# A change to a kernel

A Trainium2 kernel in Tile. Each change is traced through the code before it is run; then its result is given, and at the end why.

## The inputs

From the reference program:

~~~python
D_MODEL = 1024
BATCH = 1
SEQ = 256
DEPTH = 2
HEAD_DIM = 64
A_HEADS = 8
IDX_HEADS = 4
IDX_DIM = 64
TOPK_MAX = 256
B_HEADS = 4
B_VDIM = 2 * HEAD_DIM
D_A = A_HEADS * HEAD_DIM
D_B = B_HEADS * B_VDIM
FFN_HIDDEN = -(-8 * D_MODEL // (3 * 256)) * 256
ROPE_THETA = 10000.0
EPS = 1e-6
DENSE_Q_BLOCK = 128
SPARSE_Q_BLOCK = 32
POS_OFFSET_MAX = 4096
IN_WIDTHS = (D_A, D_A, D_A,
             IDX_HEADS * IDX_DIM, IDX_DIM, IDX_HEADS,
             B_HEADS * 2 * HEAD_DIM, B_HEADS * 2 * HEAD_DIM, D_B,
             2 * D_MODEL)
D_IN = sum(IN_WIDTHS)
kernel_name = "hybrid_dsa_diffattn_gated_swiglu"
_drawn_inputs = setup_inputs
def setup_inputs(seed: int = 0) -> dict:
    key = jax.random.key(seed)
    ks = jax.random.split(key, 20)
    f32 = jnp.float32
    def dense(k, shape, fan_in):
        return jax.random.normal(k, shape, f32) * (fan_in ** -0.5)
    def gain(k, shape):
        return 1.0 + 0.02 * jax.random.normal(k, shape, f32)
    x = jax.random.normal(ks[0], (BATCH, SEQ, D_MODEL), f32)
    offset = jax.random.randint(ks[1], (BATCH, 1), 0, POS_OFFSET_MAX, dtype=jnp.int32)
    positions = (offset + jnp.arange(SEQ, dtype=jnp.int32)[None, :]).astype(jnp.int32)
    return {
        "x": x,
        "positions": positions,
        "attn_norm": gain(ks[2], (DEPTH, D_MODEL)),
        "w_in": dense(ks[3], (DEPTH, D_MODEL, D_IN), D_MODEL),
        "gate_bias": 0.1 * jax.random.normal(ks[4], (DEPTH, 2 * D_MODEL), f32),
        "a_q_norm": gain(ks[5], (DEPTH, HEAD_DIM)),
        "a_k_norm": gain(ks[6], (DEPTH, HEAD_DIM)),
        "idx_k_norm": gain(ks[7], (DEPTH, IDX_DIM)),
        "b_q_norm": gain(ks[8], (DEPTH, HEAD_DIM)),
        "b_k_norm": gain(ks[9], (DEPTH, HEAD_DIM)),
        "diff_lambda": 0.1 * jax.random.normal(ks[10], (DEPTH, 4, HEAD_DIM), f32),
        "b_subln": gain(ks[11], (DEPTH, B_VDIM)),
        "w_up_a": dense(ks[12], (DEPTH, D_A, D_MODEL), D_A),
        "w_up_b": dense(ks[13], (DEPTH, D_B, D_MODEL), D_B),
        "w_out": dense(ks[14], (DEPTH, D_MODEL, D_MODEL), D_MODEL),
        "ffn_norm": gain(ks[15], (DEPTH, D_MODEL)),
        "w_ffn_in": dense(ks[16], (DEPTH, D_MODEL, 2 * FFN_HIDDEN), D_MODEL),
        "w_ffn_out": dense(ks[17], (DEPTH, FFN_HIDDEN, D_MODEL), FFN_HIDDEN),
    }
def setup_inputs(seed=0):
    import zlib
    import numpy as np
    out = dict(_drawn_inputs(seed))
    spreads = {}
    factors = {'a_q_norm': 8.0,
     'a_k_norm': 8.0,
     'idx_k_norm': 3.534,
     'b_q_norm': 3.821,
     'b_k_norm': 3.76,
     'b_subln': 3.839}
    for name, (base, spread) in spreads.items():
        noise = np.random.default_rng([zlib.crc32(name.encode()), seed]).standard_normal(out[name].shape)
        drawn = base * np.exp(spread * noise) if base else spread * noise
        out[name] = __import__('jax').numpy.asarray(drawn.astype(out[name].dtype))
    for name, factor in factors.items():
        out[name] = (out[name] * factor).astype(out[name].dtype)
    return out
~~~

## The kernel

This version passes the check below.

~~~python
import math
from contextlib import ExitStack
import numpy as np
import concourse.bass as bass
import concourse.tile as tile
from concourse import mybir
from concourse._compat import with_exitstack
F32 = mybir.dt.float32
F32R = mybir.dt.float32r
I32 = mybir.dt.int32
AF = mybir.ActivationFunctionType
ALU = mybir.AluOpType
AX = mybir.AxisListType
PSUM = bass.MemoryType.PSUM
P = 128
S = 256
D = 1024
DEPTH = 2
NT = S // P
FF = 2816
NFO = FF // 256
TAIL = 3
EPS = 1e-6
TOPK = S // 4
NEG = -1.0e30
MARK = -3.0e38
CUT = -1.0e37
A_Q, A_K, A_V = 0, 512, 1024
IDX = 1536
IDXW = 256 + 64 + 4
B_Q, B_K, B_V = IDX + IDXW, IDX + IDXW + 512, IDX + IDXW + 1024
GATE = IDX + IDXW + 1536
LAM_INIT = [0.8 - 0.6 * math.exp(-0.3 * l) for l in range(DEPTH)]
KIND = {"aq": 0, "ak": 1, "ik": 2, "bq": 3, "bk": 4}
DIST = 0
RING = 4
RAWS = 8
PARTS = 1
T2K = 17
BEHIND = -150
STEPS_A = (3, 5, 6, 9, 10, 12)
STEPS_B = (2, 3, 4, 6, 7, 8)
A_AT, B_AT = (1, 7), (1, 3)
QK_T, IX_T, SC_AT = 4, 4, 1
WARM = 4
MT_AT, FI_AT = 3, 3
WO = ((0, 0, 0), (0, 1, 0), (0, 0, 1), (1, 0, 0), (1, 1, 0), (0, 1, 1), (1, 0, 1), (1, 1, 1))
BLOCKS = ("ak", "gA0", "aq", "av", "bk", "gA1", "bq", "bv", "gB0", "uA", "gB1", "uB")
def unit_order():
    o = [("ix", 0), ("ix", 1)]
    def blk(n):
        o.extend([(n, 0), (n, 1)])
    for n in BLOCKS:
        blk(n)
    o.extend([("wo", i) for i in range(4)])
    for s in range(NFO):
        blk(f"fi{s}")
        if 0 < s <= NFO - TAIL:
            o.append(("fo", s - 1))
    o.extend([("fo", s) for s in range(NFO - TAIL, NFO)])
    return o
ORDER = unit_order()
PACKED = [u for u in ORDER if u[0] != "ix"]
@with_exitstack
def tile_trunk(ctx, tc, x, positions, wpk, widx, gnorm, gbias, gqk, dlam, subln, const, invf, out):
    nc = tc.nc
    cp = ctx.enter_context(tc.tile_pool(name="cp", bufs=1))
    wp = ctx.enter_context(tc.tile_pool(name="wp", bufs=1))
    pp = ctx.enter_context(tc.tile_pool(name="pp", bufs=1))
    tp = ctx.enter_context(tc.tile_pool(name="tp", bufs=2))
    sp = ctx.enter_context(tc.tile_pool(name="sp", bufs=6))
    ps = ctx.enter_context(tc.tile_pool(name="ps", bufs=4, space=PSUM))
    def small(w, name, tag=None, bufs=6):
        return sp.tile([P, w], F32, name=name, tag=tag or f"s{w}", bufs=bufs)
    def t2k(shape, name, dt=F32):
        return tp.tile(shape, dt, name=name, tag="t2k", bufs=T2K)
    def b8(shape, name, dt=F32):
        return pp.tile(shape, dt, name=name, tag="b8", bufs=5)
    def bank(name):
        return ps.tile([P, 512], F32, name=name, tag="ps", bufs=8)
    seq, uidx = [], {}
    for l in range(DEPTH):
        n = 0
        for nm in ORDER:
            uidx[(l,) + nm] = len(seq)
            if nm[0] == "ix":
                seq.append((widx[l, nm[1]], 4 * IDXW))
            else:
                seq.append((wpk[l, n], 2048))
                n += 1
    ready, split = [], [0]
    def split_half(prio=0):
        i, j = divmod(split[0], 2)
        split[0] += 1
        src, w = seq[i]
        c = slice(j * (w // 2), (j + 1) * (w // 2))
        with tc.high_priority(offset=prio):
            if j == 0:
                ready.append([wp.tile([P, 2048], F32R, name=f"w{h}{i}", tag="w" + h, bufs=RING) for h in "hl"])
            hi, lo = ready[i]
            raw = wp.tile([P, 1024], F32, name=f"raw{i}{j}", tag="raw", bufs=RAWS)[:, :w // 2]
            nc.sync.dma_start(raw, src[:, c])
            n = w // 2 // PARTS
            for k in range(PARTS):
                c = slice(j * (w // 2) + k * n, j * (w // 2) + (k + 1) * n)
                piece = raw[:, k * n:(k + 1) * n]
                nc.scalar.activation(hi[:, c], piece, AF.Copy)
                nc.vector.tensor_tensor(lo[:, c], piece, hi[:, c].bitcast(F32), ALU.subtract)
    def ensure(k):
        while split[0] < 2 * min(k + 1, len(seq)):
            split_half(BEHIND)
    def unit(l, name, i, kc, w):
        u = uidx[(l, name, i)]
        ensure(u + DIST)
        return [a[:, :kc * w].rearrange("p (a b) -> p a b", a=kc) for a in ready[u]]
    clock = {"q": 0, "n": 0}
    pend = []
    def later(d, fn):
        clock["n"] += 1
        pend.append((clock["q"] + d, clock["n"], fn))
    def tick():
        clock["q"] += 1
        while True:
            due = sorted([p for p in pend if p[0] <= clock["q"]], key=lambda p: p[:2])
            if not due:
                return
            pend.remove(due[0])
            due[0][2]()
    def thread(steps, start):
        for i, s in steps:
            later(start + i, s)
    def drain():
        while pend:
            tick()
    def mm3(acc, stat, mov, first, last):
        (sh, sl), (mh, ml) = stat, mov
        nc.tensor.matmul(acc, lhsT=sh, rhs=mh, start=first, stop=False)
        nc.tensor.matmul(acc, lhsT=sh, rhs=ml, start=False, stop=False)
        nc.tensor.matmul(acc, lhsT=sl, rhs=mh, start=False, stop=last)
    def tok(xT, kc, t):
        return [a[:, kc, t * P:(t + 1) * P] for a in xT]
    def transposes(b, src, chunks):
        for j, c in enumerate(chunks):
            nc.tensor.transpose(b[:, j * P:(j + 1) * P], src[:, c * P:(c + 1) * P], ident)
    xs = [cp.tile([P, D], F32, name=f"x{t}") for t in range(NT)]
    for c in range(2):
        nc.sync.dma_start(xs[0][:, 512 * c:512 * c + 512], x[0, :P, 512 * c:512 * c + 512])
    cst = cp.tile([P, 3 * P], F32, name="cst")
    ident, cb = cst[:, :P], cst[:, P:3 * P]
    mhalf = cp.tile([P, 8], F32, name="mhalf")
    nc.gpsimd.memset(mhalf, -0.5)
    def row(src, r, c, name):
        a = t2k([P, 512], name)
        nc.sync.dma_start(a, src[r:r + 1, 512 * c:512 * c + 512].to_broadcast([P, 512]))
        return a
    def gain_row(r, name):
        return [row(gnorm, r, c, f"{name}{c}") for c in range(2)]
    junk = cp.tile([P, 512], F32, name="junk")
    def rsqrt(dst, src, n):
        w = dst.shape[-1]
        nc.gpsimd.tensor_scalar(dst, src, 1.0 / n, EPS, ALU.mult, ALU.add)
        nc.gpsimd.tensor_tensor(dst, dst, mhalf[:, :w], ALU.pow)
    def hilo(dh, dl_, src):
        nc.scalar.activation(dh, src, AF.Copy)
        nc.vector.tensor_tensor(dl_, src, dh.bitcast(F32), ALU.subtract)
    def heads(v, n):
        return v.rearrange("p (h d) -> p h d", h=n)
    def halves(v):
        return v.rearrange("p h (two d) -> p h two d", two=2)
    def new_norm(name, g):
        return {"h": {}, "g": g, "name": name, "ss": {},
                "T": (b8([P, 8, S], name + "Th", F32R), b8([P, 8, S], name + "Tl", F32R))}
    def norm_half(N, t, c):
        if t not in N["ss"]:
            N["ss"][t] = small(2, f"{N['name']}ss{t}")
        cs = slice(512 * c, 512 * c + 512)
        nc.scalar.activation(junk, xs[t][:, cs], AF.Square, accum_out=N["ss"][t][:, c:c + 1])
    def norm_sum(N, t):
        N["r", t] = r = small(1, f"{N['name']}r{t}")
        ss = N["ss"][t]
        nc.gpsimd.tensor_tensor(r, ss[:, 0:1], ss[:, 1:2], ALU.add)
        rsqrt(r, r, D)
    def norm_scale(N, t):
        r = N["r", t]
        for c in range(2):
            cs = slice(512 * c, 512 * c + 512)
            N["h"][t, c] = t2k([P, 512], f"{N['name']}h{t}{c}")
            nc.vector.scalar_tensor_tensor(N["h"][t, c], xs[t][:, cs], r, N["g"][c], ALU.mult, ALU.mult)
    def norm_T(N, t):
        for g in range(2):
            b = bank(f"{N['name']}T{t}{g}")
            transposes(b, N["h"][t, g], range(4))
            hilo(*[a[:, 4 * g:4 * g + 4, t * P:(t + 1) * P] for a in N["T"]], heads(b, 4))
    def consts_in(l):
        gq = t2k([P, 512], f"gq{l}")[:, :320].rearrange("p (a b) -> p a b", a=5)
        nc.sync.dma_start(gq, gqk[l:l + 1, :].to_broadcast([P, 320]).rearrange("p (a b) -> p a b", a=5))
        sb = cp.tile([P, 1], F32, name=f"sb{l}")
        nc.sync.dma_start(sb, subln[l:l + 1, :].rearrange("o p -> p o"))
        dl = t2k([P, 512], f"dl{l}")
        nc.sync.dma_start(dl[:, :256], dlam[l:l + 1, :].to_broadcast([P, 256]))
        return gq, dl, sb
    with tc.manual_schedule(engines={mybir.EngineType.DVE, mybir.EngineType.Activation}):
        idle = t2k([P, 512], "idle")
        nc.vector.memset(idle, 0.0)
        warm = bank("warm")
        for _ in range(WARM):
            nc.tensor.matmul(warm, lhsT=idle[:, :P], rhs=idle, start=True, stop=True)
        posi = cp.tile([P, NT], I32, name="posi")
        nc.scalar.dma_start(posi, positions.rearrange("o (t p) -> p (o t)", p=P))
        ivf = cp.tile([P, 32], F32, name="ivf")
        nc.scalar.dma_start(ivf, invf.to_broadcast([P, 32]))
        nc.gpsimd.dma_start(ident, const[:, :P])
        nc.gpsimd.dma_start(cb, const[:, P:])
        NA = new_norm("a0", gain_row(0, "ga0"))
        for c in range(2):
            norm_half(NA, 0, c)
        norm_sum(NA, 0)
        C1 = 6.28125
        C2 = 0.00193023681640625
        C3 = 2.0 * math.pi - C1 - C2
        MAGIC = 12582912.0
        posf = cp.tile([P, NT], F32, name="posf")
        nc.vector.tensor_copy(posf, posi)
        rr = t2k([P, 512], "angle")
        ang, k, r = rr[:, :128], rr[:, 128:256], rr[:, 256:384]
        for t in range(NT):
            nc.vector.tensor_scalar(ang[:, 64 * t:64 * t + 32], ivf, posf[:, t:t + 1], None, ALU.mult)
            nc.vector.tensor_copy(ang[:, 64 * t + 32:64 * t + 64], ang[:, 64 * t:64 * t + 32])
        kv = k.rearrange("p (t two d) -> p two t d", t=NT, two=2)
        av = ang.rearrange("p (t two d) -> p two t d", t=NT, two=2)
        for j, turn in ((0, 0.25), (1, 0.0)):
            nc.vector.tensor_scalar(kv[:, j], av[:, j], 1.0 / (2.0 * math.pi), turn, ALU.mult, ALU.add)
        nc.vector.tensor_scalar(k, k, MAGIC, None, ALU.add)
        nc.vector.tensor_scalar(k, k, MAGIC, None, ALU.subtract)
        nc.vector.scalar_tensor_tensor(r, k, -C1, ang, ALU.mult, ALU.add)
        nc.vector.scalar_tensor_tensor(r, k, -C2, r, ALU.mult, ALU.add)
        nc.vector.scalar_tensor_tensor(r, k, -C3, r, ALU.mult, ALU.add)
        rv = r.rearrange("p (t two d) -> p two t d", t=NT, two=2)
        nc.vector.tensor_scalar(rv[:, 0], rv[:, 0], math.pi / 2, None, ALU.add)
        nc.vector.tensor_scalar(r, r, 3.1415925, -3.1415925, ALU.min, ALU.max)
        pl = cp.tile([P, NT, 2, 64], F32, name="plain")
        nc.scalar.activation(pl[:, :, :, 32:], r.rearrange("p (t two d) -> p t two d", t=NT, two=2), AF.Sin)
        nc.gpsimd.tensor_copy(pl[:, :, 0, :32], pl[:, :, 0, 32:])
        nc.gpsimd.tensor_scalar(pl[:, :, 1, :32], pl[:, :, 1, 32:], -1.0, None, ALU.mult)
        plain = [pl[:, t] for t in range(NT)]
        norm_scale(NA, 0)
        split_half()
        norm_T(NA, 0)
        split_half()
        for c in range(2):
            nc.sync.dma_start(xs[1][:, 512 * c:512 * c + 512], x[0, P:, 512 * c:512 * c + 512])
        split_half()
        for c in range(2):
            norm_half(NA, 1, c)
        norm_sum(NA, 1)
        split_half()
        C0 = consts_in(0)
        norm_scale(NA, 1)
    def layer_consts(l, gq, dl, sb):
        nc.gpsimd.tensor_scalar(sb, sb, 1.0 - LAM_INIT[l], None, ALU.mult)
        tabs = []
        for t in range(NT):
            cg = pp.tile([P, 5, 64], F32, name=f"cg{l}{t}", tag=f"cg{t}")
            sg = pp.tile([P, 5, 64], F32, name=f"sg{l}{t}", tag=f"sg{t}")
            nc.gpsimd.tensor_tensor(cg, gq, plain[t][:, 0:1, :].to_broadcast([P, 5, 64]), ALU.mult)
            gv = gq.rearrange("p a (two d) -> p a two d", two=2)
            for half in range(2):
                nc.gpsimd.tensor_tensor(
                    sg[:, :, 32 * half:32 * half + 32], gv[:, :, 1 - half, :],
                    plain[t][:, 1:2, 32 * half:32 * half + 32].to_broadcast([P, 5, 32]), ALU.mult)
            tabs.append((cg, sg))
        dv = dl[:, :256].rearrange("p (a two d) -> p a two d", a=2, two=2)
        pr = heads(dl[:, 256:384], 2)
        nc.vector.tensor_tensor(pr, dv[:, :, 0, :], dv[:, :, 1, :], ALU.mult)
        e2 = cp.tile([P, 2], F32, name=f"e2{l}")
        nc.vector.tensor_reduce(e2, pr, AX.X, ALU.add)
        nlam = cp.tile([P, 1], F32, name=f"nlam{l}")
        def lam():
            tc.keep_in_program_order(nc.scalar.activation(e2, e2, AF.Exp))
            nc.vector.tensor_tensor(nlam, e2[:, 1:2], e2[:, 0:1], ALU.subtract)
            nc.vector.tensor_scalar(nlam, nlam, -LAM_INIT[l], None, ALU.add)
        return tabs, sb, nlam, lam
    lays = [layer_consts(0, *C0), None]
    def rope(dst, src, cg, sg, n, name):
        b = t2k([P, 512], name + "b")[:, :n * 64]
        nc.vector.tensor_tensor(dst, src, cg[:, None, :].to_broadcast([P, n, 64]), ALU.mult)
        nc.vector.tensor_tensor(halves(heads(b, n)), halves(src)[:, :, ::-1, :],
                                halves(sg[:, None, :].to_broadcast([P, n, 64])), ALU.mult)
        nc.vector.tensor_tensor(dst, dst, heads(b, n), ALU.add)
    def qk_finish(acc, l, t, kind, dst, rq=None):
        name = f"{kind}{l}{t}"
        cg, sg = lays[l][0][t]
        i = KIND[kind]
        r = small(8, name + "r") if rq is None else rq
        for h in range(8):
            nc.scalar.activation(junk[:, 64 * h:64 * h + 64], acc[:, 64 * h:64 * h + 64], AF.Square,
                                 accum_out=r[:, h:h + 1])
        rsqrt(r, r, 64)
        if rq is None:
            src = t2k([P, 512], name + "xn")
            nc.vector.tensor_tensor(heads(src, 8), heads(acc, 8), r[:, :, None].to_broadcast([P, 8, 64]), ALU.mult)
        else:
            src = acc
            nc.vector.tensor_scalar(r, r, 0.125, None, ALU.mult)
        q = t2k([P, 512], name + "q")
        rope(heads(q, 8), heads(src, 8), cg[:, i, :], sg[:, i, :], 8, name)
        def fin():
            b = bank(name + "T")
            transposes(b, q, range(4))
            nc.scalar.activation(dst(), heads(b, 4), AF.Copy)
        later(QK_T, fin)
    def idx_finish(acc, l, t, I):
        name = f"ix{l}{t}"
        cg, sg = lays[l][0][t]
        iw = I["iw"][t]
        nc.vector.tensor_scalar(iw, acc[:, 320:324], 0.5, None, ALU.mult)
        r = small(1, name + "r")
        nc.scalar.activation(junk[:, :64], acc[:, 256:320], AF.Square, accum_out=r)
        rsqrt(r, r, 64)
        q = t2k([P, 512], name + "q")
        rope(heads(q[:, :256], 4), heads(acc[:, :256], 4), plain[t][:, 0, :], plain[t][:, 1, :], 4, name)
        kn = q[:, 384:448]
        nc.vector.tensor_scalar(kn, acc[:, 256:320], r, None, ALU.mult)
        rope(heads(q[:, 256:320], 1), heads(kn, 1), cg[:, 2, :], sg[:, 2, :], 1, name + "k")
        nc.vector.tensor_copy(q[:, 320:384], q[:, 256:320])
        def fin():
            b = bank(name + "T")
            transposes(b, q, range(3))
            nc.scalar.activation(I["iqT"][t], heads(b[:, :256], 2), AF.Copy)
            nc.scalar.activation(I["ikT"][:, t * P:(t + 1) * P], b[:, 256:384], AF.Copy)
            later(SC_AT, lambda: indexer(l, t, I))
        later(IX_T, fin)
    def indexer(l, t, I):
        K = (t + 1) * P
        o = S - K
        name = f"sc{l}{t}"
        iqT, ikT, iw, nb = I["iqT"][t], I["ikT"], I["iw"][t], I["nb"][t]
        w = nb[:, :K]
        d = [bank(f"{name}d{j}") for j in range(2)]
        for pr in range(2):
            for j in range(2):
                nc.tensor.matmul(d[j][:, pr * S:pr * S + K], lhsT=iqT[64 * j:64 * j + 64, pr, :],
                                 rhs=ikT[64 * j:64 * j + 64, :K], start=True, stop=True)
        for j in range(2):
            rd = t2k([P, 512], f"{name}r{j}")
            dv = heads(d[j], 2)[:, :, :K]
            rv = heads(rd, 2)[:, :, :K]
            nc.scalar.activation(rv, dv, AF.Relu, scale=0.125)
            for pr in range(2):
                prev = cb[:, o:o + K] if pr == 0 and j == 0 else w
                nc.vector.scalar_tensor_tensor(w, rv[:, pr, :], iw[:, 2 * pr + j:2 * pr + j + 1], prev,
                                               ALU.mult, ALU.add)
        for _ in range(TOPK // 8):
            m8 = small(8, name + "m8", "m8", 2)
            nc.vector.max(m8, w)
            nc.vector.match_replace(w, m8, w, MARK)
        nc.vector.tensor_scalar(w, w, CUT, NEG, ALU.is_gt, ALU.mult)
        if t == 0:
            nc.vector.tensor_tensor(w, w, cb[:, o:o + K], ALU.min)
    def qk(st, name, qT, kT, c, K):
        st["d"] = [bank(f"{name}l{j}") for j in range(2)]
        for i in range(2):
            for j in range(2):
                nc.tensor.matmul(st["d"][j][:, i * S:i * S + K], lhsT=qT[64 * j:64 * j + 64, c + i, :],
                                 rhs=kT[64 * j:64 * j + 64, c + i, :K], start=True, stop=True)
    def exps(st, name, c, K, bias, s, rq):
        i = c % 2
        m = t2k([P, 512], name + "m")
        mx = small(2, name + "x", "mx")
        for j in range(2):
            nc.vector.tensor_tensor_reduce(m[:, j * S:j * S + K], st["d"][j][:, i * S:i * S + K], bias, 1.0, MARK,
                                           ALU.add, ALU.max, accum_out=mx[:, j:j + 1])
        r = rq[:, 2 * c:2 * c + 2]
        nc.vector.scalar_tensor_tensor(mx, mx, -1.0, r, ALU.mult, ALU.mult)
        for j in range(2):
            nc.scalar.activation(m[:, j * S:j * S + K], m[:, j * S:j * S + K], AF.Exp, bias=mx[:, j:j + 1],
                                 scale=r[:, j:j + 1], accum_out=s[:, j:j + 1])
        return m
    def pair_steps(STEPS, st, first, exp_fn, T_fn, pv_fn, fin):
        return [
            (0, lambda: (first(), st["qk"](0), exp_fn(0), exp_fn(1))),
            (STEPS[0], lambda: T_fn(0)),
            (STEPS[1], lambda: (T_fn(1), pv_fn(0))),
            (STEPS[2], lambda: (st["qk"](2), exp_fn(2), exp_fn(3), pv_fn(1))),
            (STEPS[3], lambda: T_fn(2)),
            (STEPS[4], lambda: (T_fn(3), pv_fn(2))),
            (STEPS[5], lambda: (pv_fn(3), fin())),
        ]
    def attn_a(l, t, q, kT, v, nb, yT, rq):
        K = (t + 1) * P
        n = t + 1
        st = {"e": {}, "eT": {}}
        def first():
            st["pv"] = bank(f"Apv{l}{t}")
            st["s"] = small(8, f"As{l}{t}", "As", 2)
        st["qk"] = lambda c: qk(st, f"A{l}{t}{c}", q[t], kT, c, K)
        def exp_fn(c):
            st["e"][c] = exps(st, f"A{l}{t}{c}", c, K, nb[:, :K], st["s"][:, 2 * c:2 * c + 2], rq)
        def T_fn(c):
            b = bank(f"A{l}{t}{c}T")
            e = st["e"].pop(c)
            for j in range(2):
                for k in range(n):
                    nc.tensor.transpose(b[:, (n * j + k) * P:(n * j + k + 1) * P],
                                        e[:, j * S + k * P:j * S + k * P + P], ident)
            eT = t2k([P, 512], f"A{l}{t}{c}eT")
            nc.scalar.activation(eT[:, :2 * K], b[:, :2 * K], AF.Copy)
            st["eT"][c] = eT
        def pv_fn(c):
            eT = st["eT"].pop(c)
            for j in range(2):
                h = 2 * c + j
                for k in range(n):
                    nc.tensor.matmul(st["pv"][:, 64 * h:64 * h + 64],
                                     lhsT=eT[:, (n * j + k) * P:(n * j + k + 1) * P],
                                     rhs=v[:, k, 64 * h:64 * h + 64], start=(k == 0), stop=(k == n - 1))
        def fin():
            r = small(8, f"Ar{l}{t}")
            nc.vector.reciprocal(r, st["s"])
            y = t2k([P, 512], f"Ay{l}{t}")
            nc.vector.tensor_tensor(heads(y, 8), heads(st["pv"], 8), r[:, :, None].to_broadcast([P, 8, 64]), ALU.mult)
            def yt():
                b = bank(f"AyT{l}{t}")
                transposes(b, y, range(4))
                hilo(*[a[:, :, t * P:(t + 1) * P] for a in yT], heads(b, 4))
            later(2, yt)
        return pair_steps(STEPS_A, st, first, exp_fn, T_fn, pv_fn, fin)
    def attn_b(l, t, q, kT, v, yT, rq):
        K = (t + 1) * P
        n = t + 1
        o = S - K
        st = {"e": {}, "eT": {}}
        _, sb, nlam, _ = lays[l]
        def first():
            st["pv"] = bank(f"Bpv{l}{t}")
            st["s"] = small(8, f"Bs{l}{t}", "As", 2)
            st["r"] = small(8, f"Br{l}{t}", "Br", 2)
        st["qk"] = lambda c: qk(st, f"B{l}{t}{c}", q[t], kT, c, K)
        def exp_fn(h):
            name = f"B{l}{t}{h}"
            s = st["s"][:, 2 * h:2 * h + 2]
            r = st["r"][:, 2 * h:2 * h + 2]
            e = exps(st, name, h, K, cb[:, o:o + K], s, rq)
            nc.vector.reciprocal(r, s)
            cf = small(1, name + "c", "cf")
            nc.vector.scalar_tensor_tensor(cf, r[:, 1:2], nlam, s[:, 0:1], ALU.mult, ALU.mult)
            nc.vector.scalar_tensor_tensor(e[:, :K], e[:, S:S + K], cf, e[:, :K], ALU.mult, ALU.add)
            st["e"][h] = e
        def T_fn(h):
            b = bank(f"B{l}{t}{h}T")
            transposes(b, st["e"].pop(h), range(n))
            eT = t2k([P, 512], f"B{l}{t}{h}eT")
            nc.scalar.activation(eT[:, :K], b[:, :K], AF.Copy)
            st["eT"][h] = eT
        def pv_fn(h):
            eT = st["eT"].pop(h)
            for k in range(n):
                nc.tensor.matmul(st["pv"][:, P * h:P * h + P], lhsT=eT[:, k * P:(k + 1) * P],
                                 rhs=v[:, k, P * h:P * h + P], start=(k == 0), stop=(k == n - 1))
        def fin():
            name = f"Bf{l}{t}"
            ss = small(4, name + "ss")
            for h in range(4):
                nc.scalar.activation(junk[:, P * h:P * h + P], st["pv"][:, P * h:P * h + P], AF.Square,
                                     accum_out=ss[:, h:h + 1])
            r1 = st["r"].rearrange("p (h c) -> p h c", c=2)[:, :, 0]
            w = small(4, name + "w")
            nc.vector.tensor_tensor(w, ss, r1, ALU.mult)
            nc.vector.tensor_tensor(w, w, r1, ALU.mult)
            rsqrt(w, w, P)
            nc.vector.tensor_tensor(w, w, r1, ALU.mult)
            y = t2k([P, 512], name + "y")
            nc.vector.tensor_tensor(heads(y, 4), heads(st["pv"], 4), w[:, :, None].to_broadcast([P, 4, P]), ALU.mult)
            def yt():
                b = bank(name + "T")
                transposes(b, y, range(4))
                yh, yl = [a[:, :, t * P:(t + 1) * P] for a in yT]
                nc.scalar.activation(yh, heads(b, 4), AF.Copy, scale=sb)
                nc.vector.scalar_tensor_tensor(yl, heads(b, 4), sb, yh.bitcast(F32), ALU.mult, ALU.subtract)
            later(3, yt)
        return pair_steps(STEPS_B, st, first, exp_fn, T_fn, pv_fn, fin)
    def by_tok(acc, xT, t, W, k0, nk, first, last):
        for kc in range(nk):
            mm3(acc, tok(xT, k0 + kc, t), [a[:, kc, :] for a in W], first and kc == 0, last and kc == nk - 1)
    def tok_block(l, name, xT, t, evac, ncol=512, mid=None):
        acc = bank(f"{name}{l}{t}")
        for half in range(2):
            by_tok(acc[:, :ncol], xT, t, unit(l, name, half, 4, ncol), 4 * half, 4, half == 0, half == 1)
            if half == 1:
                evac(acc)
            if ncol == 512 or half == 1:
                tick()
            if half == 0 and mid:
                mid()
    def gates(l, g, c, xT, dst):
        gb = row(gbias, l, 2 * (g == "gB") + c, f"{g}{l}{c}b")
        for t in range(NT):
            tok_block(l, f"{g}{c}", xT, t, lambda acc: nc.vector.tensor_tensor(
                dst[:, t, 512 * c:512 * c + 512], acc, gb, ALU.add))
    def ups(l, g, yT, evac):
        for t in range(NT):
            for c in range(2):
                acc = bank(f"{g}{l}{c}{t}")
                by_tok(acc, yT, t, unit(l, g, c, 4, 512), 0, 4, True, True)
                evac(c, t, acc)
                tick()
    for l in range(DEPTH):
        xT = NA["T"]
        I = {"iqT": [pp.tile([P, 2, P], F32, name=f"iqT{l}{t}", tag=f"iqT{t}") for t in range(NT)],
             "ikT": pp.tile([P, S], F32, name=f"ikT{l}", tag="ikT"),
             "iw": [cp.tile([P, 4], F32, name=f"iw{l}{t}") for t in range(NT)],
             "nb": [pp.tile([P, S], F32, name=f"nb{l}{t}", tag=f"nb{t}") for t in range(NT)]}
        KV = [b8([P, 2, 1024], f"KV{i}{l}") for i in range(2)]
        K8 = [a[:, 0].rearrange("p (c k) -> p c k", c=4) for a in KV]
        V8 = [a[:, 1].rearrange("p (t d) -> p t d", t=NT) for a in KV]
        Q = {"aq": {}, "bq": {}}
        def q_dst(kind, t):
            def f():
                Q[kind][t] = t2k([P, 4, P], f"{kind}T{l}{t}")
                return Q[kind][t]
            return f
        def k_dst(i, t):
            return lambda: K8[i][:, :, t * P:(t + 1) * P]
        def k_fin(kind, i, t):
            return lambda acc: qk_finish(acc, l, t, kind, k_dst(i, t))
        RQ = {(kind, t): cp.tile([P, 8], F32, name=f"rq{kind}{l}{t}") for kind in ("aq", "bq") for t in range(NT)}
        def q_fin(kind, t):
            return lambda acc: qk_finish(acc, l, t, kind, q_dst(kind, t), RQ[kind, t])
        def v_fin(i, t):
            return lambda acc: nc.scalar.activation(V8[i][:, t, :], acc, AF.Copy)
        gA, gB, yA, yB, mT = [], [], [], [], []
        cols = [slice(512 * c, 512 * c + 512) for c in range(2)]
        def y_tiles(n):
            return [pp.tile([P, 4, S], F32R, name=f"{n}{h}{l}", tag="yT", bufs=2) for h in "hl"]
        def up_a(c, t, acc):
            nc.vector.tensor_tensor(gA[0][:, t, cols[c]], acc, gA[0][:, t, cols[c]], ALU.mult)
        def up_b(c, t, acc):
            m = t2k([P, 512], f"m{l}{c}{t}")
            nc.vector.tensor_tensor(m, acc, gB[0][:, t, cols[c]], ALU.mult)
            nc.vector.tensor_tensor(m, m, gA[0][:, t, cols[c]], ALU.add)
            def fin():
                b = bank(f"mT{l}{c}{t}")
                transposes(b, m, range(4))
                hilo(*[a[:, 4 * c:4 * c + 4, t * P:(t + 1) * P] for a in mT], heads(b, 4))
            later(MT_AT, fin)
        for name in BLOCKS:
            if name[0] == "g":
                G, c = (gA if name[1] == "A" else gB), int(name[2])
                if c == 0:
                    G.append(b8([P, NT, D], f"{name}{l}"))
                gates(l, name[:2], c, xT, G[0])
                if c == 1:
                    nc.scalar.activation(G[0], G[0], AF.Sigmoid)
            elif name == "uA":
                ups(l, "uA", yA, up_a)
                yB += y_tiles("yB")
            elif name == "uB":
                mT += [b8([P, 8, S], f"mT{h}{l}", F32R) for h in "hl"]
                ups(l, "uB", yB, up_b)
            else:
                for t in range(NT):
                    if name == "ak":
                        tok_block(l, "ix", xT, t, lambda acc: idx_finish(acc, l, t, I), IDXW)
                    fin = {"ak": lambda: k_fin("ak", 0, t), "bk": lambda: k_fin("bk", 1, t),
                           "aq": lambda: q_fin("aq", t), "bq": lambda: q_fin("bq", t),
                           "av": lambda: v_fin(0, t), "bv": lambda: v_fin(1, t)}[name]()
                    tok_block(l, name, xT, t, fin, mid=(lambda: norm_T(NA, 1)) if name == "ak" and t == 0 else None)
                    if name == "av" and t == 0:
                        yA += y_tiles("yA")
                        for i in range(NT):
                            thread(attn_a(l, i, Q["aq"], K8[0], V8[0], I["nb"][i], yA, RQ["aq", i]), A_AT[i])
                    if name == "bv" and t == 0:
                        lays[l][3]()
                        for i in range(NT):
                            thread(attn_b(l, i, Q["bq"], K8[1], V8[1], yB, RQ["bq", i]), B_AT[i])
        NF = new_norm(f"f{l}", gain_row(DEPTH + l, f"gf{l}"))
        wacc = {}
        for n, (c, k, t) in enumerate(WO):
            if n == 7:
                norm_T(NF, 0)
            if k == 0:
                wacc[c, t] = bank(f"wo{l}{c}{t}")
            by_tok(wacc[c, t], mT, t, unit(l, "wo", 2 * c + k, 4, 512), 4 * k, 4, k == 0, k == 1)
            if k == 1:
                cs = slice(512 * c, 512 * c + 512)
                nc.vector.tensor_tensor(xs[t][:, cs], xs[t][:, cs], wacc[c, t], ALU.add)
                norm_half(NF, t, c)
                if c == 1:
                    norm_sum(NF, t)
                    norm_scale(NF, t)
            tick()
        fT = NF["T"]
        aT = {}
        if l + 1 < DEPTH:
            lays[l + 1] = layer_consts(l + 1, *consts_in(l + 1))
        facc = {}
        def fi_fin(s, t, acc):
            g = t2k([P, 512], f"sg{l}{s}{t}")
            nc.scalar.activation(g[:, :S], acc[:, :S], AF.Silu)
            nc.vector.tensor_tensor(g[:, S:], g[:, :S], acc[:, S:], ALU.mult)
            def fin():
                b = bank(f"aTT{l}{s}{t}")
                transposes(b, g, range(2, 4))
                a = t2k([P, 2, 2, P], f"aT{l}{s}{t}", F32R)
                hilo(a[:, 0], a[:, 1], heads(b[:, :S], 2))
                aT[s, t] = a
            later(FI_AT, fin)
        def fo_part(s, t, c):
            W = unit(l, "fo", s, 2, D)
            if (t, c) not in facc:
                facc[t, c] = bank(f"fo{l}{t}{c}")
            for kc in range(2):
                mm3(facc[t, c], [aT[s, t][:, j, kc] for j in range(2)],
                    [w[:, kc, 512 * c:512 * c + 512] for w in W], s == 0 and kc == 0, s == NFO - 1 and kc == 1)
        def slab(s, t, mid=None):
            tok_block(l, f"fi{s}", fT, t, lambda acc: fi_fin(s, t, acc), mid=mid)
        slab(0, 0)
        slab(1, 0, mid=lambda: norm_T(NF, 1))
        for s in range(NFO):
            for t in range(NT):
                if s > 1 or t:
                    slab(s, t)
            if 0 < s <= NFO - TAIL:
                for t in range(NT):
                    for c in range(2):
                        fo_part(s - 1, t, c)
                    tick()
        if l + 1 < DEPTH:
            NA = new_norm(f"a{l + 1}", gain_row(l + 1, f"ga{l + 1}"))
        for t in range(NT):
            for c in range(2):
                for s in range(NFO - TAIL, NFO):
                    if t == 1 and c == 1 and s == NFO - 2 and l + 1 < DEPTH:
                        norm_T(NA, 0)
                    fo_part(s, t, c)
                cs = slice(512 * c, 512 * c + 512)
                nc.vector.tensor_tensor(xs[t][:, cs], xs[t][:, cs], facc[t, c], ALU.add)
                if l + 1 < DEPTH:
                    norm_half(NA, t, c)
                else:
                    nc.sync.dma_start(out[0, t * P:(t + 1) * P, cs], xs[t][:, cs])
                tick()
            if l + 1 < DEPTH:
                norm_sum(NA, t)
                norm_scale(NA, t)
def pack(w_in, w_up_a, w_up_b, w_out, w_ffn_in, w_ffn_out):
    wpk = np.empty((DEPTH, len(PACKED), P, 2048), np.float32)
    widx = np.empty((DEPTH, 2, P, 4 * IDXW), np.float32)
    col = {"ak": A_K, "aq": A_Q, "av": A_V, "bk": B_K, "bq": B_Q, "bv": B_V,
           "gA0": GATE, "gA1": GATE + 512, "gB0": GATE + 1024, "gB1": GATE + 1536}
    def lay(w):
        return w.reshape(w.shape[0] // P, P, w.shape[1]).transpose(1, 0, 2).reshape(P, -1)
    for l in range(DEPTH):
        for h in range(2):
            widx[l, h] = lay(w_in[l, 512 * h:512 * h + 512, IDX:IDX + IDXW])
        for n, (name, i) in enumerate(PACKED):
            if name in col:
                w = w_in[l, 512 * i:512 * i + 512, col[name]:col[name] + 512]
            elif name in ("uA", "uB"):
                w = (w_up_a if name == "uA" else w_up_b)[l, :, 512 * i:512 * i + 512]
            elif name == "wo":
                c, k = divmod(i, 2)
                w = w_out[l, 512 * k:512 * k + 512, 512 * c:512 * c + 512]
            elif name.startswith("fi"):
                c = 256 * int(name[2:])
                w = w_ffn_in[l, 512 * i:512 * i + 512]
                w = np.concatenate([w[:, c:c + 256], w[:, FF + c:FF + c + 256]], axis=1)
            else:
                w = w_ffn_out[l, 256 * i:256 * i + 256, :]
            wpk[l, n] = lay(w)
    return wpk, widx
def kernel(x, positions, attn_norm, w_in, gate_bias, a_q_norm, a_k_norm, idx_k_norm, b_q_norm, b_k_norm,
           diff_lambda, b_subln, w_up_a, w_up_b, w_out, ffn_norm, w_ffn_in, w_ffn_out):
    import concourse.bacc as bacc
    from concourse.bass_utils import run_bass_kernel_spmd
    f = np.asarray
    wpk, widx = pack(f(w_in), f(w_up_a), f(w_up_b), f(w_out), f(w_ffn_in), f(w_ffn_out))
    i = np.arange(P)
    tri = i[None, :] > i[:, None]
    const = np.zeros((P, 3 * P), np.float32)
    const[:, :P] = np.eye(P)
    const[:, 2 * P:3 * P][tri] = NEG
    invf = (np.float32(1) / (10000.0 ** (np.arange(0, 64, 2) / 64)).astype(np.float32)).astype(np.float32)[None]
    arrays = {
        "x": f(x), "positions": f(positions), "wpk": wpk, "widx": widx,
        "gnorm": np.concatenate([f(attn_norm), f(ffn_norm)], axis=0),
        "gbias": f(gate_bias),
        "gqk": np.concatenate([f(a) for a in (a_q_norm, a_k_norm, idx_k_norm, b_q_norm, b_k_norm)], axis=1),
        "dlam": f(diff_lambda).reshape(DEPTH, 256),
        "subln": f(b_subln), "const": const, "invf": invf,
    }
    arrays = {k: np.ascontiguousarray(v) for k, v in arrays.items()}
    nc = bacc.Bacc("TRN2", target_bir_lowering=False, num_devices=1)
    aps = {k: nc.dram_tensor(k, v.shape, mybir.dt.from_np(v.dtype), kind="ExternalInput").ap()
           for k, v in arrays.items()}
    out = nc.dram_tensor("out", (1, S, D), F32, kind="ExternalOutput").ap()
    with tile.TileContext(nc) as tc:
        with tc.manual_schedule(engines={mybir.EngineType.PE, mybir.EngineType.Pool}):
            tile_trunk(tc, out=out, **aps)
    r = run_bass_kernel_spmd(nc, [arrays], core_ids=[0])
    return r.results[0]["out"]
~~~

## The check

Each version is built for the chip and then run in the instruction-level simulator with its race detector on. The run must end, and the outputs must be finite and agree with the reference within bounds. A version can fail by a data race, a semaphore race, a deadlock, NaN or inf, wrong values, a read of memory that it has not written, or a refusal by the build. The simulator fills memory that was never written with NaN and refuses most reads of bytes that still belong to an earlier tile. Tile gives a tile its slot at its first write; tiles of one tag take their slots in the order in which the code first writes them, while other ready work may be reordered; a deadlock over slots is found when the kernel is built.

## Change 1, to the kernel above

~~~diff
--- before.py
+++ after.py
@@ -34,11 +34,11 @@
 KIND = {"aq": 0, "ak": 1, "ik": 2, "bq": 3, "bk": 4}
 DIST = 0
 RING = 4
-RAWS = 8
+RAWS = 5
 PARTS = 1
 T2K = 17
 BEHIND = -150
-STEPS_A = (3, 5, 6, 9, 10, 12)
+STEPS_A = (4, 6, 8, 11, 13, 14)
 STEPS_B = (2, 3, 4, 6, 7, 8)
 A_AT, B_AT = (1, 7), (1, 3)
 QK_T, IX_T, SC_AT = 4, 4, 1
~~~

### Trace

1. The diff changes two lines in one block of constants. `RAWS` 8 to 5: slots of tag `raw` (4 KiB per partition each). `STEPS_A` becomes (4, 6, 8, 11, 13, 14): the ticks at which `attn_a` issues qk, transposes, pv and `fin`. That shifts lifetimes in tags `t2k` (17), `ps` (8 banks), `As` (2), `b8` (5), the readers of `KV0` and `Q["aq"]`, and the writers of `yA`. Shapes and indices stay.

2. `raw`. `split_half` fills one raw tile by `nc.sync.dma_start(raw, src[:, c])`; the `activation` into `hi` and the subtract into `lo` read it in the same call. The prologue, with DVE and Activation held in order, makes only four of them. Later halves need a slot whose two readers come earlier in the code. Those readers need `hi`/`lo` slots (RING 4), freed by earlier PE matmuls. Five suffice, and SBUF use shrinks by 12 KiB.

3. Ticks, taking the end of `av` t=0 as 0. `bk` runs 2–6, `gA1` 6–10, `bq` 10–14, `bv` 14–18, `gB0` 18–22, `uA` 22–26, `gB1` 26–30, then `uB`. Thread A0 (start 1): 1, 5, 7, 9, 12, 14, 15, with `yt` at 17. A1 (start 7): 7, 11, 13, 15, 18, 20, 21, with `yt` at 23. B0: 17, 19, 20, 21, 23, 24, 25. B1: 19, 21, 22, 23, 25, 26, 27.

4. Is `yA` written before `uA` reads it? Token tile 0 is written at 17, and `uA` starts at 22. Its t=0, c=0 pass ends with the tick to 23, which issues `yt` of tile 1; t=1 is read from 24. One tick is left. `yB` receives its first write at 28, after `uA` has ended.

5. Are the steps still in data order? T0 at 4, T1 and pv0 at 6, qk2 and pv1 at 8, T2 at 11, T3 and pv2 at 13, pv3 and `fin` at 14. Each `pop` follows its store. `Q["aq"][0]` is written at −1 and `[1]` at 1, before use; they live to 9 and 15.

6. `t2k` near tick 21: A1 has eT3 and y, B0 about three tiles, B1 about three, two `bq` tiles, one gate row and a scratch tile, about twelve of 17. Near 15 there are about ten. No shortage.

7. `As` has two slots: As0 1–15, As1 7–21, Bs0 17–21. Bs1 is first written at 19, where both slots are still held in code order; formerly A1 finished at 19, ahead of B1. Does this close a cycle? As1's last reader is `nc.vector.reciprocal(r, st["s"])`. It needs only the sums written by the exps of ticks 7 and 15 and a slot of `s8` (six). It needs no PE work of ticks 16–21. The manual schedule outside the prologue names PE and Pool only, so DVE may issue this reciprocal before B1's exp. The slot then frees, before PE reaches B1's T0 at 21.

8. `b8` has five slots: the two `xT` tiles, KV0, KV1, gA. `gB` is first written by the `gates` evacuation at clock 19. `xT` is needed by gB1, KV1 by B, gA by `up_b`, so KV0 must go; its last reader is A1's pv3, now at 21 rather than 19. Does PE reach pv3 without the evacuation? PE needs banks: gB0's first accumulator stays held, plus gB0's second, pv of A1, pv of B0, B1's two qk banks and passing T banks, about seven of eight. pv3 needs eT3, from e3 (tick 15) through a PE transpose and an ACT copy, none touching `gB`. It runs, KV0 frees, and the DVE evacuation follows late.

9. Other banks: A0's pv lives 7–15, A1's 13–21, B0's 20–25, B1's 22–27. With an accumulator and two qk banks the sum stays below eight. Each pv head's group still closes before the next opens in its bank, so clearing written-bits on `start` (the Trainium skill, "PSUM — Partial Sum Buffer") harms no open sum.

10. `lam()`, kept in program order, sits at clock 16, before both delayed writes, so it traps neither.

11. Values are unchanged, and Tile orders the moved accesses. The riskiest access is the first write of `gB` at 19 while KV0 is held to 21; it is closed because A1's pv3 waits on nothing that this write produces. What remains is a possible slot deadlock if the builder held DVE in code order; the printed engine set argues against it. The forecast is a pass.

Verdict before the run: it passes the check (chance of passing: 77 in 100).

### Result

The version passed the check.

## Why change 1 passed

A near version read memory that it had not written, or went out of bounds:

~~~text
RuntimeError: Attempt to read data for sbuf tensor yAh0_752 (id: 134) accessed memory that's uninitialized
~~~

From that version to this one:

~~~diff
--- before.py
+++ after.py
@@ -39,5 +39,5 @@
 T2K = 17
 BEHIND = -150
-STEPS_A = (3, 5, 8, 11, 13, 16)
+STEPS_A = (4, 6, 8, 11, 13, 14)
 STEPS_B = (2, 3, 4, 6, 7, 8)
 A_AT, B_AT = (1, 7), (1, 3)
~~~

The tight place here is `yA`. With the end of `av` t=0 as tick 0, `uA` occupies ticks 22 to 26, and `ups` first reads token tile 1 at clock 24. Tile 1's thread starts at 7, so the last entry of `STEPS_A` decides. With 14, `fin` runs at 21 and `later(2, yt)` issues the `hilo` write at 23, one tick ahead. Token tile 0 is written at 17 and read at 22.

In the near version the last entry is 16: `fin` runs at 23 and `yt` at 25. The `by_tok` for t=1, c=0 is emitted at 24, so its `lhsT` slice of `yAh0` has no earlier writer. Tile orders accesses by the order in which the code traces them, so it has no write to wait for. The message names `yAh0` as uninitialized; that it is the token-tile-1 half is likely, since tile 0 was due at 19. The rule comes from the message and the code's tick arithmetic.

The slot reversals also hold. `gB` is first written at clock 19, while `KV0` is read until 21, and `Bs1` is first written at 19, while `As1` is read until 21. Neither release depends on those later writes, and DVE outside the prologue is not in the manual schedule.

On a chip. No chip run of this version is shown, and a pass in the simulator leaves that open.

The trace in hindsight. The forecast was right. Step 4 decided it: it set the `yt` of tile 1 at 23 against the read from 24, the very margin that the near version loses. Steps 7 and 8 found two slot reversals that the new steps create, the `As` tag and `b8`, and closed both by dependence.

The `t2k` count in step 6 ("about twelve of 17") and the bank sums in steps 8 and 9 are estimates, not full counts.

The passing build settles the doubt left in step 11: no slot deadlock arises over `gB`, `As`, `t2k` or the banks. It also settles that `RAWS` of 5 suffices.

To carry over. When a change moves the steps of a delayed software pipeline, compute the tick of the last write of each token tile, including the extra `later` delay, and compare it with the clock at which the consuming block is emitted. Then check each tag whose first write now precedes the old tile's last read in the code.
